# A change to a kernel

A Trainium2 kernel in Tile for eight cores. Each change is traced through the code before it is run; then its result is given, and at the end why.

## The inputs

From the reference program:

~~~python
D_MODEL = 2048
BATCH = 1
SEQ = 512
DEPTH = 1
D_MIX = D_MODEL
NSA_WIDTH = D_MIX // 2
NSA_HEAD_DIM = 64
NSA_HEADS = NSA_WIDTH // NSA_HEAD_DIM
NSA_KV_HEADS = 4
NSA_GROUP = NSA_HEADS // NSA_KV_HEADS
NSA_KV_WIDTH = NSA_KV_HEADS * NSA_HEAD_DIM
CMP_BLOCK = 32
CMP_STRIDE = 16
CMP_HIDDEN = 4 * NSA_HEAD_DIM
SEL_BLOCK = 64
SEL_TOP = 8
SEL_BONUS = 1.0e4
WINDOW = 512
Q_BLOCK = 128
HGRN_WIDTH = D_MIX - NSA_WIDTH
HGRN_HEAD_DIM = 128
HGRN_HEADS = HGRN_WIDTH // HGRN_HEAD_DIM
HGRN_CHUNK = 64
EPS = 1e-6
NEG_INF = -1e30
IN_SPLITS = [NSA_WIDTH] + [NSA_KV_WIDTH] * 6 + [3 * NSA_HEADS, NSA_WIDTH] + [HGRN_WIDTH] * 4
D_IN = sum(IN_SPLITS)
kernel_name = "hymba_nsa_hgrn2_layer"
_drawn_inputs = setup_float32
def setup_float32(seed: int = 0) -> dict:
    key = jax.random.key(0)
    ks = jax.random.split(key, 16)
    nrm = lambda k, shape, s: jax.random.normal(k, shape, dtype=jnp.float32) * s
    gain = lambda k, shape: 1.0 + nrm(k, shape, 0.02)
    return {
        "x": nrm(ks[0], (BATCH, SEQ, D_MODEL), 1.0),
        "norm_in": gain(ks[1], (DEPTH, D_MODEL)),
        "w_in": nrm(ks[2], (DEPTH, D_MODEL, D_IN), D_MODEL ** -0.5),
        "cmp_pe_k": nrm(ks[3], (DEPTH, CMP_BLOCK, NSA_HEAD_DIM), 0.1),
        "cmp_w1_k": nrm(ks[4], (DEPTH, CMP_BLOCK * NSA_HEAD_DIM, CMP_HIDDEN), (CMP_BLOCK * NSA_HEAD_DIM) ** -0.5),
        "cmp_w2_k": nrm(ks[5], (DEPTH, CMP_HIDDEN, NSA_HEAD_DIM), CMP_HIDDEN ** -0.5),
        "cmp_pe_v": nrm(ks[6], (DEPTH, CMP_BLOCK, NSA_HEAD_DIM), 0.1),
        "cmp_w1_v": nrm(ks[7], (DEPTH, CMP_BLOCK * NSA_HEAD_DIM, CMP_HIDDEN), (CMP_BLOCK * NSA_HEAD_DIM) ** -0.5),
        "cmp_w2_v": nrm(ks[8], (DEPTH, CMP_HIDDEN, NSA_HEAD_DIM), CMP_HIDDEN ** -0.5),
        "lower_bounds": nrm(ks[9], (DEPTH + 1, HGRN_WIDTH), 0.1),
        "nsa_out_norm": gain(ks[10], (DEPTH, NSA_WIDTH)),
        "hgrn_out_norm": gain(ks[11], (DEPTH, HGRN_WIDTH)),
        "w_out": nrm(ks[12], (DEPTH, D_MIX, D_MODEL), D_MIX ** -0.5),
        "final_norm": gain(ks[13], (D_MODEL,)),
    }
def setup_float32(seed=0):
    import zlib
    import numpy as np
    out = dict(_drawn_inputs(seed))
    spreads = {}
    factors = {'norm_in': 2.769,
     'cmp_pe_k': 8.0,
     'nsa_out_norm': 32.608,
     'hgrn_out_norm': 31.459,
     'final_norm': 7.692,
     'cmp_pe_v': 4.57}
    for name, (base, spread) in spreads.items():
        noise = np.random.default_rng([zlib.crc32(name.encode()), seed]).standard_normal(out[name].shape)
        drawn = base * np.exp(spread * noise) if base else spread * noise
        out[name] = __import__('jax').numpy.asarray(drawn.astype(out[name].dtype))
    for name, factor in factors.items():
        out[name] = (out[name] * factor).astype(out[name].dtype)
    return out
def setup_inputs():
    return {k: jnp.asarray(v).astype(jnp.bfloat16) for k, v in setup_float32(0).items()}
~~~

## The kernel

This version passes the check below. Lines that stand in the diff are not repeated here, as marked.

~~~python
import numpy as np
import ml_dtypes
import concourse.bass as bass
from concourse import mybir
BF = mybir.dt.bfloat16
F32 = mybir.dt.float32
ACT = mybir.ActivationFunctionType
ALU = mybir.AluOpType
AX = mybir.AxisListType
S = 512
D = 2048
NT = 4
NK = 16
NEG = -1e30
EPS = 1e-6
def input_shard_spec():
    return {}
def _consts():
    p = np.arange(128)[:, None]
    f = np.arange(128)[None, :]
    ident = (p == f).astype(np.float32)
    m1 = np.where(f > p, NEG, 0.0)
    m2 = np.where(p > f, NEG, 0.0)
    mc1 = np.full((128, NT, 32), NEG)
    n = np.arange(32)
    for i in range(NT):
        t = 128 * i + np.arange(128)
        ok = (16 * n[None, :] + 31 <= t[:, None]) & (n[None, :] < 31)
        mc1[:, i, :] = np.where(ok, 0.0, NEG)
    mc2 = np.full((128, 512), NEG)
    t = np.arange(512)
    for nn in range(31):
        mc2[nn] = np.where(t >= 16 * nn + 31, 0.0, NEG)
    hm = np.zeros((128, 8, 128))
    for l in range(7):
        L = 1 << l
# ... lines 37 to 44 stand in the diff
    for b in range(2):
        a = pos[:, 512 * b:512 * (b + 1)]
        a[0] = s
        a[1] = s
        a[2 + 2 * b] = 1.0
        a[3 + 2 * b] = 1.0
    a = pos[:, 1024:]
    ce = 16.0 * np.arange(31) + 31 - 256
    a[0, :31] = ce
    a[1, :31] = ce
    a[6, :31] = 1.0
    a[7, :31] = 1.0
    return pos.astype(ml_dtypes.bfloat16)
def _slopes():
# ... lines 59 to 107 stand in the diff
        wT1 = sb.tile([128, NK, 128], BF, name="wT1")
        wT2 = sb.tile([128, NK, 128], BF, name="wT2")
        wT3 = sb.tile([128, NK, 128], BF, name="wT3")
        wT4 = sb.tile([128, NK, 128], BF, name="wT4")
# ... lines 112 to 150 stand in the diff
        for a in range(2):
# ... lines 152 to 167 stand in the diff
        fA = sb.tile([128, 1], F32, name="fA")
        fnB = sb.tile([128, 1], F32, name="fnB")
# ... lines 170 to 182 stand in the diff
        nc.vector.tensor_scalar(rstd[:], ss[:], 1.0 / D, EPS, op0=ALU.mult, op1=ALU.add)
        rpow(rstd[:], rstd[:])
        hrstd = sb.tile([128, NT], F32, name="hrstd")
        nc.vector.tensor_scalar(hrstd[:], rstd[:], 0.5, None, op0=ALU.mult)
# ... lines 187 to 201 stand in the diff
                nc.tensor.matmul(rb[:, i * 128:(i + 1) * 128], lhsT=rh[:, q, i:i + 1].to_broadcast([128, 128]),
                                 rhs=ident, start=(q == 0), stop=(q == 1))
        rbc = sb.tile([128, S], F32, name="rbc")
        nc.vector.tensor_copy(rbc[:], rb[:])
        def projT(w):
            b = bank()
            for k in range(NK):
                nc.tensor.matmul(b[:], lhsT=w[:, k, :], rhs=hT[:, k, :], start=(k == 0), stop=(k == NK - 1))
            return b
        def projN(w, n, i):
            b = bank()
            for k in range(NK):
# ... lines 214 to 226 stand in the diff
        b = projT(wT3)
        qaug = [sb.tile([128, S], BF, name=f"qaug{h}") for h in range(2)]
# ... lines 229 to 248 stand in the diff
        nc.vector.tensor_copy(hb[:], hid3[:, :, 31:32])
        u = sb.tile([128, 4, 31], F32, name="u")
        nc.vector.tensor_tensor(u[:], hid3[:, :, 0:31], hb[:].to_broadcast([128, 4, 31]), op=ALU.add)
        u2 = sb.tile([128, 4, 31], F32, name="u2")
        nc.vector.tensor_tensor(u2[:], u[:], u[:], op=ALU.mult)
        nc.vector.tensor_scalar(u2[:], u2[:], 0.044715, 1.0, op0=ALU.mult, op1=ALU.add)
# ... lines 255 to 261 stand in the diff
            nc.tensor.matmul(kcp[:, 0:31], lhsT=w2[:, hh, :], rhs=ge[:, hh, 0:31], start=(hh == 0), stop=(hh == 1))
        nc.vector.tensor_scalar(kcaug[0:64, 0:31], kcp[0:64, 0:31], 0.5, None, op0=ALU.mult)
        vcp = bank("pm")
        for hh in range(2):
# ... lines 266 to 333 stand in the diff
            for h in range(nh):
# ... lines 335 to 375 stand in the diff
                nc.tensor.matmul(sc[:, h * 128:(h + 1) * 128], lhsT=kcaug[0:72, :], rhs=qaug[h][0:72, ti], start=True, stop=False)
                nc.tensor.matmul(sc[:, h * 128:(h + 1) * 128], lhsT=ident, rhs=mc2[:, ti], start=False, stop=True)
            nc.scalar.activation(pc[:].rearrange("p h t -> p (h t)"), sc[:, 0:256], ACT.Exp)
            ob = bank("ob")
            o3 = ob[:, 0:390].rearrange("p (h b d) -> p h b d", h=2, b=3)
            for h in range(2):
                nc.tensor.matmul(o3[:, h, 2, :], lhsT=pc[:, h, :], rhs=vcaug[:], start=True, stop=True)
                for a in range(2):
                    st = bank("st")
                    for j in range(i + 1):
                        nc.tensor.matmul(st[:, j * 128:(j + 1) * 128], lhsT=kaug[a][0:72, j * 128:(j + 1) * 128],
                                         rhs=qaug[h][0:72, ti], start=True, stop=(j < i))
                    nc.tensor.matmul(st[:, i * 128:n], lhsT=ident, rhs=m2, start=False, stop=True)
                    pT = wk.tile([128, 512], BF, name="pT", tag="pT")
                    nc.scalar.activation(pT[:, 0:n], st[:, 0:n], ACT.Exp)
                    for j in range(i + 1):
                        nc.tensor.matmul(o3[:, h, a, :], lhsT=pT[:, j * 128:(j + 1) * 128], rhs=vaug[a][:, j, :],
                                         start=(j == 0), stop=(j == i))
            sc6 = wk.tile([128, 2, 3], F32, name="sc6", tag="sc6")
            nc.vector.tensor_scalar(sc6[:], o3[:, :, :, 64], 1e-30, None, op0=ALU.max)
            nc.vector.reciprocal(sc6[:], sc6[:])
            g3 = gt[:, i, :].rearrange("p (h b) -> p h b", h=2)
            nc.vector.tensor_tensor(sc6[:, :, 0:2], sc6[:, :, 0:2], g3[:, :, 1:3], op=ALU.mult)
            nc.vector.tensor_tensor(sc6[:, :, 2:3], sc6[:, :, 2:3], g3[:, :, 0:1], op=ALU.mult)
            oc = wk.tile([128, 2, 64], F32, name="oc", tag="oc")
            for h in range(2):
                nc.vector.tensor_scalar(oc[:, h, :], o3[:, h, 0, 0:64], sc6[:, h, 0:1], None, op0=ALU.mult)
                for bb in (1, 2):
# ... lines 404 to 477 stand in the diff
~~~

## The check

Each version is built for the chip and then run in the instruction-level simulator with its race detector on. The run must end, and the outputs must be finite and agree with the reference within bounds. A version can fail by a data race, a semaphore race, a deadlock, NaN or inf, wrong values, a read of memory that it has not written, or a refusal by the build. The simulator fills memory that was never written with NaN and refuses most reads of bytes that still belong to an earlier tile. Tile gives a tile its slot at its first write; tiles of one tag take their slots in the order in which the code first writes them, while other ready work may be reordered; a deadlock over slots is found when the kernel is built. The race detector takes semaphore waits and drains, with what follows from them, as order. Queue order serves between TensorE's matmuls and transposes, except in the row-tile case below; on another engine it does not order a compute instruction's write after an earlier compute instruction's read, whatever the distance. It also counts as data races, when nothing orders them, two engines on one PSUM bank and 32-partition quadrant, reads included; two matmuls from different row tiles of one tiling mode into one bank and quadrant; and two Pool instructions in which different Q7 cores both read or both write the same 16 partitions, the cores being counted from each operand's start partition. A wait on an engine's compute instruction covers its earlier compute instructions. Most reads of SBUF or PSUM bytes last written under another tensor's name are refused, padding included.

## Change 1, to the kernel above

~~~diff
--- before.py
+++ after.py
@@ -37,8 +37,8 @@
         same = (p // (2 * L)) == (f // (2 * L))
         hm[:, l, :] = same & ((p % (2 * L)) < L) & ((f % (2 * L)) >= L)
     hm[:, 7, :] = ident
-    c = np.concatenate([ident, m1, m2, mc1.reshape(128, -1), mc2, hm.reshape(128, -1)], axis=1)
-    return c.astype(ml_dtypes.bfloat16)
+    c = np.concatenate([m1, m2, mc1.reshape(128, -1), mc2, hm.reshape(128, -1)], axis=1)
+    return ident.astype(ml_dtypes.bfloat16), c.astype(ml_dtypes.bfloat16)
 def _augc():
     pos = np.zeros((8, 512 * 2 + 128), np.float32)
     s = np.arange(512) - 256.0
@@ -59,49 +59,50 @@
     s = (2.0 ** (-8.0 * np.arange(1, 17) / 16)).astype(np.float32)
     hi = s.astype(ml_dtypes.bfloat16)
     lo = (s - hi.astype(np.float32)).astype(ml_dtypes.bfloat16)
-    out = np.zeros((8, 2, 32), ml_dtypes.bfloat16)
+    out = np.zeros((8, NT, 2, 32), ml_dtypes.bfloat16)
     for c in range(8):
         for h in range(2):
-            out[c, h, 0] = hi[2 * c + h]
-            out[c, h, 1] = lo[2 * c + h]
-    return out.reshape(8, 64)
+            out[c, :, h, 0] = hi[2 * c + h]
+            out[c, :, h, 1] = lo[2 * c + h]
+    return out.reshape(8, NT * 64)
 def kernel(tc, ins, outs):
     nc = tc.nc
     pid = nc.sync.partition_id()
     grp = pid // 2
+    apid = nc.scalar.partition_id()
     sp = nc.sync
+    aq = nc.scalar
     w_in = ins["w_in"][0]
-    cdram = nc.inline_tensor(_consts(), name="cpack")
+    GRP = [list(range(8))]
+    idn, cpk = _consts()
+    idram = nc.inline_tensor(idn, name="ipack")
+    cdram = nc.inline_tensor(cpk, name="cpack")
     adram = nc.inline_tensor(_augc(), name="apack")
     sdram = nc.inline_tensor(_slopes(), name="spack")
     with tc.sbuf_pool(name="sb", bufs=1) as sb, tc.sbuf_pool(name="wk", bufs=3) as wk, \
             tc.psum_pool(name="ps", bufs=1) as ps:
-        NB = {"pj": 2, "lg": 2, "st": 2, "ob": 1, "pm": 1}
-        def bank(tag="pj", dt=F32):
+        NB = {"mm": 3, "st": 2, "ob": 2, "pm": 1}
+        def bank(tag="mm", dt=F32):
             return ps.tile([128, 512 if dt == F32 else 1024], dt, name=tag, tag=tag, bufs=NB[tag])
-        mhalf = sb.tile([128, 4], F32, name="mhalf")
+        mhalf = sb.tile([128, 8], F32, name="mhalf")
         nc.gpsimd.memset(mhalf[:], -0.5)
         def rpow(dst, src):
             nc.gpsimd.tensor_tensor(dst, src, mhalf[:, 0:src.shape[1]], op=ALU.pow)
+        identt = sb.tile([128, 128], BF, name="identt")
+        ident = identt[:]
+        aq.dma_start(out=ident, in_=idram[:, :])
+        rows = sb.tile([128, 128], BF, name="rows")
+        nc.vector.memset(rows[:], 0.0)
+        aq.dma_start(out=rows[0:16, :], in_=ins["norm_in"][0].rearrange("(k p) -> k p", p=128))
+        aq.dma_start(out=rows[96:98, :], in_=ins["lower_bounds"][:, bass.ds(apid * 128, 128)])
+        aq.dma_start(out=rows[98:99, :], in_=ins["nsa_out_norm"][:, bass.ds(apid * 128, 128)])
+        aq.dma_start(out=rows[99:100, :], in_=ins["hgrn_out_norm"][:, bass.ds(apid * 128, 128)])
+        aq.dma_start(out=rows[32:48, :], in_=ins["cmp_pe_k"][0].rearrange("(j h) d -> j (h d)", h=2))
+        aq.dma_start(out=rows[64:80, :], in_=ins["cmp_pe_v"][0].rearrange("(j h) d -> j (h d)", h=2))
         xt = sb.tile([128, NT, D], BF, name="xt", tag="xt")
         x2 = ins["x"][0].rearrange("(i p) d -> p i d", p=128)
         for i in range(NT):
             sp.dma_start(out=xt[:, i, :], in_=x2[:, i, :])
-        cp = sb.tile([128, 128 * 3 + 128 + 512 + 1024], BF, name="cp")
-        nc.scalar.dma_start(out=cp[:], in_=cdram[:, :])
-        ident = cp[:, 0:128]
-        m1 = cp[:, 128:256]
-        m2 = cp[:, 256:384]
-        mc1 = cp[:, 384:512].rearrange("p (i n) -> p i n", i=NT)
-        mc2 = cp[:, 512:1024]
-        hm = cp[:, 1024:2048].rearrange("p (l t) -> p l t", l=8)
-        rows = sb.tile([128, 128], BF, name="rows")
-        nc.vector.memset(rows[:], 0.0)
-        nc.scalar.dma_start(out=rows[0:16, :], in_=ins["norm_in"][0].rearrange("(k p) -> k p", p=128))
-        nc.scalar.dma_start(out=rows[32:48, :], in_=ins["cmp_pe_k"][0].rearrange("(j h) d -> j (h d)", h=2))
-        nc.scalar.dma_start(out=rows[64:80, :], in_=ins["cmp_pe_v"][0].rearrange("(j h) d -> j (h d)", h=2))
-        lbo = nc.scalar.partition_id()
-        nc.scalar.dma_start(out=rows[96:98, :], in_=ins["lower_bounds"][:, bass.ds(lbo * 128, 128)])
         def wload(tile, c0, off, n):
             sp.dma_start(out=tile[:, :, c0:c0 + n],
                          in_=w_in[:, bass.ds(off, n)].rearrange("(k p) c -> p k c", p=128))
@@ -112,39 +113,41 @@
         wT5 = sb.tile([128, NK, 128], BF, name="wT5")
         wN1 = sb.tile([128, NK, 262], BF, name="wN1")
         wN2 = sb.tile([128, NK, 256], BF, name="wN2")
-        wload(wT1, 0, grp * 64 + 1024, 64)
-        wload(wT1, 64, grp * 64 + 1280, 64)
+        wload(wT5, 0, pid * 128 + 4656, 128)
+        wload(wT4, 0, pid * 128 + 3632, 128)
         wload(wT2, 0, grp * 64 + 1536, 64)
         wload(wT2, 64, grp * 64 + 2048, 64)
         wload(wT3, 0, pid * 128, 128)
-        wload(wT5, 0, pid * 128 + 4656, 128)
-        wload(wT4, 0, pid * 128 + 3632, 128)
+        maug = sb.tile([128, NT, 64], BF, name="maug")
+        sp.dma_start(out=maug[:].rearrange("p i c -> p (i c)"), in_=sdram[bass.ds(pid, 1), :].to_broadcast([128, NT * 64]))
+        maug4 = maug[:].rearrange("p i (h c) -> p i h c", h=2)
+        kaug = [sb.tile([128, 512], BF, name=f"kaug{b}") for b in range(2)]
+        kcaug = sb.tile([128, 128], BF, name="kcaug")
+        nc.gpsimd.memset(kcaug[0:64, :], 0.0)
+        sp.dma_start(out=kaug[0][64:72, :], in_=adram[:, 0:512])
+        sp.dma_start(out=kaug[1][64:72, :], in_=adram[:, 512:1024])
+        sp.dma_start(out=kcaug[64:72, :], in_=adram[:, 1024:1152])
+        wload(wT1, 0, grp * 64 + 1024, 64)
+        wload(wT1, 64, grp * 64 + 1280, 64)
+        cp = sb.tile([128, 128 * 2 + 128 + 512 + 1024], BF, name="cp")
+        sp.dma_start(out=cp[:], in_=cdram[:, :])
+        m1 = cp[:, 0:128]
+        m2 = cp[:, 128:256]
+        mc1 = cp[:, 256:384].rearrange("p (i n) -> p i n", i=NT)
+        mc2 = cp[:, 384:896]
+        hm = cp[:, 896:1920].rearrange("p (l t) -> p l t", l=8)
         wload(wN1, 0, grp * 64 + 1792, 64)
         wload(wN1, 64, grp * 64 + 2304, 64)
         wload(wN1, 128, pid * 6 + 2560, 6)
         wload(wN1, 134, pid * 128 + 2608, 128)
-        w1k = sb.tile([128, NK, 256], BF, name="w1k")
-        w1v = sb.tile([128, NK, 256], BF, name="w1v")
-        sp.dma_start(out=w1k[:], in_=ins["cmp_w1_k"][0].rearrange("(k p) c -> p k c", p=128))
-        sp.dma_start(out=w1v[:], in_=ins["cmp_w1_v"][0].rearrange("(k p) c -> p k c", p=128))
-        wload(wN2, 0, pid * 128 + 5680, 128)
-        wload(wN2, 128, pid * 128 + 6704, 128)
+        w1 = sb.tile([128, 2, NK, 256], BF, name="w1", tag="w1")
+        sp.dma_start(out=w1[:, 0], in_=ins["cmp_w1_k"][0].rearrange("(k p) c -> p k c", p=128))
+        sp.dma_start(out=w1[:, 1], in_=ins["cmp_w1_v"][0].rearrange("(k p) c -> p k c", p=128))
         w2 = sb.tile([128, 2, 128], BF, name="w2")
         sp.dma_start(out=w2[:, :, 0:64], in_=ins["cmp_w2_k"][0].rearrange("(k p) c -> p k c", p=128))
         sp.dma_start(out=w2[:, :, 64:128], in_=ins["cmp_w2_v"][0].rearrange("(k p) c -> p k c", p=128))
-        gbc = sb.tile([128, 2, 128], BF, name="gbc")
-        sp.dma_start(out=gbc[:, 0, :], in_=ins["nsa_out_norm"][:, bass.ds(pid * 128, 128)].to_broadcast([128, 128]))
-        sp.dma_start(out=gbc[:, 1, :], in_=ins["hgrn_out_norm"][:, bass.ds(pid * 128, 128)].to_broadcast([128, 128]))
-        maug = sb.tile([128, NT, 64], BF, name="maug")
-        for i in range(NT):
-            sp.dma_start(out=maug[:, i, :], in_=sdram[bass.ds(pid, 1), :].to_broadcast([128, 64]))
-        maug4 = maug[:].rearrange("p i (h c) -> p i h c", h=2)
-        kaug = [sb.tile([128, 512], BF, name=f"kaug{b}") for b in range(2)]
-        kcaug = sb.tile([128, 128], BF, name="kcaug")
-        nc.vector.memset(kcaug[0:64, :], 0.0)
-        sp.dma_start(out=kaug[0][64:72, :], in_=adram[:, 0:512])
-        sp.dma_start(out=kaug[1][64:72, :], in_=adram[:, 512:1024])
-        sp.dma_start(out=kcaug[64:72, :], in_=adram[:, 1024:1152])
+        wload(wN2, 0, pid * 128 + 5680, 128)
+        wload(wN2, 128, pid * 128 + 6704, 128)
         wo = sb.tile([128, NK, 256], BF, name="wo")
         wod = ins["w_out"][0].rearrange("(a r p) c -> p r a c", a=2, p=128)
         wo4 = wo[:].rearrange("p (r a) c -> p r a c", a=2)
@@ -152,16 +155,18 @@
             sp.dma_start(out=wo4[:, :, a, :], in_=wod[:, :, a, bass.ds(pid * 256, 256)])
         xres = sb.tile([128, NT, 256], BF, name="xres")
         sp.dma_start(out=xres[:], in_=x2[:, :, bass.ds(pid * 256, 256)])
-        fbc = sb.tile([128, D], BF, name="fbc")
-        sp.dma_start(out=fbc[:], in_=ins["final_norm"][None, :].to_broadcast([128, D]))
+        fbc = sb.tile([128, 256], BF, name="fbc")
+        sp.dma_start(out=fbc[:], in_=ins["final_norm"][None, bass.ds(pid * 256, 256)].to_broadcast([128, 256]))
         pr = bank("pm", BF)
         nc.tensor.transpose(pr[:, 0:128], rows[:], ident)
         cols = sb.tile([128, 128], BF, name="cols")
         nc.vector.tensor_copy(cols[:], pr[:, 0:128])
-        gcol = sb.tile([128, 16], F32, name="gcol")
-        nc.vector.tensor_copy(gcol[:], cols[:, 0:16])
+        gcol = sb.tile([128, 16, 1], F32, name="gcol")
+        nc.vector.tensor_copy(gcol[:, :, 0], cols[:, 0:16])
         dl = sb.tile([128, 1], F32, name="dl")
         nc.vector.tensor_tensor(dl[:], cols[:, 96:97], cols[:, 97:98], op=ALU.subtract)
+        ogn = sb.tile([128, 2], F32, name="ogn")
+        nc.vector.tensor_copy(ogn[:], cols[:, 98:100])
         thl = sb.tile([128, 1], F32, name="thl")
         nc.scalar.activation(thl[:], dl[:], ACT.Tanh, scale=0.5)
         fB = sb.tile([128, 1], F32, name="fB")
@@ -170,13 +175,26 @@
         nc.vector.tensor_scalar(fB[:], thl[:], -0.25, 0.25, op0=ALU.mult, op1=ALU.add)
         nc.vector.tensor_scalar(fA[:], fB[:], -1.0, 1.0, op0=ALU.mult, op1=ALU.add)
         nc.vector.tensor_scalar(fnB[:], fB[:], -1.0, None, op0=ALU.mult)
+        hT = sb.tile([128, NK, S], BF, name="hT", tag="hT")
         ss = sb.tile([128, NT], F32, name="ss")
         for i in range(NT):
-            if i % 2 == 0:
-                jk = wk.tile([128, D], BF, name="junk", tag="junk", bufs=2)
+            ti = slice(i * 128, (i + 1) * 128)
+            for g in range(2):
+                pt = bank("st" if g else "mm", BF)
+                for k in range(8):
+                    kk = 8 * g + k
+                    nc.tensor.transpose(pt[:, k * 128:(k + 1) * 128], xt[:, i, kk * 128:(kk + 1) * 128], ident)
+                nd = 4 if g else 8
+                nc.vector.tensor_tensor(hT[:, 8 * g:8 * g + nd, ti], pt[:, 0:nd * 128].rearrange("p (k t) -> p k t", t=128),
+                                        gcol[:, 8 * g:8 * g + nd, :].to_broadcast([128, nd, 128]), op=ALU.mult)
+                for k in range(nd, 8):
+                    nc.scalar.activation(hT[:, 8 * g + k, ti], pt[:, k * 128:(k + 1) * 128], ACT.Copy,
+                                         scale=gcol[:, 8 * g + k, :])
+        for i in range(NT):
+            jk = wk.tile([128, D], BF, name="junk", tag="junk", bufs=2)
+            if i < 3:
                 nc.scalar.activation(jk[:], xt[:, i, :], ACT.Square, accum_out=ss[:, i:i + 1])
             else:
-                jk = wk.tile([128, D], BF, name="junk", tag="junk", bufs=2)
                 nc.vector.scalar_tensor_tensor(jk[:], xt[:, i, :], 1.0, xt[:, i, :], op0=ALU.mult, op1=ALU.mult,
                                                accum_out=ss[:, i:i + 1])
         rstd = sb.tile([128, NT], F32, name="rstd")
@@ -187,15 +205,6 @@
         rh = sb.tile([128, 2, NT], BF, name="rh")
         nc.vector.tensor_copy(rh[:, 0, :], rstd[:])
         nc.vector.tensor_tensor(rh[:, 1, :], rstd[:], rh[:, 0, :], op=ALU.subtract)
-        hT = sb.tile([128, NK, S], BF, name="hT", tag="hT")
-        for k in range(NK):
-            pt = bank("pj" if k % 2 else "st", BF)
-            for i in range(NT):
-                nc.tensor.transpose(pt[:, i * 128:(i + 1) * 128], xt[:, i, k * 128:(k + 1) * 128], ident)
-            if k % 2 == 0:
-                nc.vector.tensor_scalar(hT[:, k, :], pt[:, 0:512], gcol[:, k:k + 1], None, op0=ALU.mult)
-            else:
-                nc.scalar.activation(hT[:, k, :], pt[:, 0:512], ACT.Copy, scale=gcol[:, k:k + 1])
         rb = bank("pm")
         for i in range(NT):
             for q in range(2):
@@ -214,13 +223,32 @@
                 nc.tensor.matmul(b[:, 0:n], lhsT=hT[:, k, i * 128:(i + 1) * 128], rhs=w[:, k, :],
                                  start=(k == 0), stop=(k == NK - 1))
             return b
-        kcv = [sb.tile([128, S], BF, name=f"kcv{b}") for b in range(2)]
-        b = projT(wT1)
-        for a in range(2):
-            src = b[64 * a:64 * a + 64, :]
-            r = rbc[64 * a:64 * a + 64, :]
-            nc.vector.tensor_tensor(kcv[a][0:64, :], src, r, op=ALU.mult)
-            nc.vector.tensor_tensor(kcv[a][64:128, 0:511], src[:, 1:512], r[:, 1:512], op=ALU.mult)
+        Ks, Qs = [], []
+        for l in range(9):
+            kb = sb.tile([128, S], BF, name=f"kb{l}")
+            qb = sb.tile([128, S], BF, name=f"qb{l}")
+            if 0 < l < 7:
+                nc.gpsimd.memset(kb[:], 0.0)
+            if l < 7:
+                nc.gpsimd.memset(qb[:], 0.0)
+            Ks.append(kb)
+            Qs.append(qb)
+        b = projT(wT5)
+        fz = sb.tile([128, S], F32, name="fz")
+        nc.vector.tensor_tensor(fz[:], b[:], rbc[:], op=ALU.mult)
+        th = sb.tile([128, S], F32, name="th")
+        nc.scalar.activation(th[:], fz[:], ACT.Tanh, scale=0.5)
+        ff = sb.tile([128, S], F32, name="ff")
+        nc.vector.tensor_scalar(ff[:], th[:], fB[:], fA[:], op0=ALU.mult, op1=ALU.add)
+        KS = sb.tile([128, S], F32, name="KS")
+        nc.gpsimd.tensor_scalar(KS[:], th[:], fnB[:], fB[:], op0=ALU.mult, op1=ALU.add)
+        b = projT(wT4)
+        qh = sb.tile([128, S], F32, name="qh")
+        nc.vector.tensor_tensor(qh[:], b[:], rbc[:], op=ALU.mult)
+        QP = sb.tile([128, S], F32, name="QP")
+        nc.vector.tensor_tensor(QP[:], qh[:], ff[:], op=ALU.mult)
+        qhb = sb.tile([128, S], BF, name="qhb")
+        nc.scalar.activation(qhb[:], qh[:], ACT.Copy)
         b = projT(wT2)
         for a in range(2):
             nc.vector.tensor_tensor(kaug[a][0:64, :], b[64 * a:64 * a + 64, :], rbc[64 * a:64 * a + 64, :], op=ALU.mult)
@@ -229,20 +257,106 @@
         for h in range(2):
             nc.vector.scalar_tensor_tensor(qaug[h][0:64, :], b[64 * h:64 * h + 64, :], 0.125,
                                            rbc[64 * h:64 * h + 64, :], op0=ALU.mult, op1=ALU.mult)
-        for i in range(NT):
+        def augrows(nr):
             pm = bank("pm", BF)
-            nc.tensor.transpose(pm[0:64, 0:128], maug[:, i, :], ident)
+            for i in range(NT):
+                nc.tensor.transpose(pm[0:64, i * 128:(i + 1) * 128], maug[:, i, :], ident)
             for h in range(2):
-                nc.vector.tensor_copy(qaug[h][64:66, i * 128:(i + 1) * 128], pm[32 * h:32 * h + 2, 0:128])
+                nc.vector.tensor_copy(qaug[h][64:64 + nr, :], pm[32 * h:32 * h + nr, 0:512])
+        augrows(2)
+        kcv = [sb.tile([128, S], BF, name=f"kcv{b}") for b in range(2)]
+        b = projT(wT1)
+        for a in range(2):
+            src = b[64 * a:64 * a + 64, :]
+            r = rbc[64 * a:64 * a + 64, :]
+            nc.vector.tensor_tensor(kcv[a][0:64, :], src, r, op=ALU.mult)
+            nc.vector.tensor_tensor(kcv[a][64:128, 0:511], src[:, 1:512], r[:, 1:512], op=ALU.mult)
+        T = ff
+        for l in range(9):
+            L = 1 << l
+            nb = S // (2 * L)
+            q3 = QP[:].rearrange("p (b h t) -> p b h t", h=2, t=L)
+            k3 = KS[:].rearrange("p (b h t) -> p b h t", h=2, t=L)
+            qd = Qs[l][:].rearrange("p (b h t) -> p b h t", h=2, t=L)
+            kd = Ks[l][:].rearrange("p (b h t) -> p b h t", h=2, t=L)
+            nc.scalar.activation(qd[:, :, 1, :], q3[:, :, 1, :], ACT.Copy)
+            if l == 0:
+                nc.scalar.activation(Ks[0][:], KS[:], ACT.Copy)
+            else:
+                nc.scalar.activation(kd[:, :, 0, :], k3[:, :, 0, :], ACT.Copy)
+            if l == 8:
+                break
+            t3 = T[:, 0:2 * nb].rearrange("p (b h) -> p b h", h=2)
+            nc.vector.tensor_tensor(q3[:, :, 1, :], q3[:, :, 1, :], t3[:, :, 0:1].to_broadcast([128, nb, L]), op=ALU.mult)
+            nc.gpsimd.tensor_tensor(k3[:, :, 0, :], k3[:, :, 0, :], t3[:, :, 1:2].to_broadcast([128, nb, L]), op=ALU.mult)
+            T2 = sb.tile([128, nb], F32, name=f"T{l}")
+            nc.vector.tensor_tensor(T2[:], t3[:, :, 0], t3[:, :, 1], op=ALU.mult)
+            T = T2
+        nm = sb.tile([128, NT, 2, 3], F32, name="nm")
+        for i in range(NT):
+            ti = slice(i * 128, (i + 1) * 128)
+            n = (i + 1) * 128
+            for h in range(2):
+                for a in range(2):
+                    lg = bank()
+                    nc.tensor.matmul(lg[:, 0:n], lhsT=qaug[h][0:66, ti], rhs=kaug[a][0:66, 0:n], start=True, stop=False)
+                    nc.tensor.matmul(lg[:, i * 128:n], lhsT=ident, rhs=m1, start=False, stop=True)
+                    nc.vector.tensor_reduce(nm[:, i, h, a:a + 1], lg[:, 0:n], axis=AX.X, op=ALU.max)
+        A7 = {}
+        for c in (1, 3):
+            bk = bank("st")
+            nc.tensor.matmul(bk[:, 0:128], lhsT=Ks[7][:, (c - 1) * 128:c * 128], rhs=Qs[7][:, c * 128:(c + 1) * 128], start=True, stop=True)
+            a7 = sb.tile([128, 128], BF, name=f"a7{c}")
+            nc.scalar.activation(a7[:], bk[:, 0:128], ACT.Copy)
+            A7[c] = a7
+        A8 = []
+        for s in range(2):
+            bk = bank("st")
+            nc.tensor.matmul(bk[:, 0:256], lhsT=Ks[8][:, s * 128:(s + 1) * 128], rhs=Qs[8][:, 256:512], start=True, stop=True)
+            a8 = sb.tile([128, 256], BF, name=f"a8{s}")
+            nc.scalar.activation(a8[:], bk[:, 0:256], ACT.Copy)
+            A8.append(a8)
+        AM = []
+        for c in range(NT):
+            cs = slice(c * 128, (c + 1) * 128)
+            am = sb.tile([128, 8, 128], BF, name=f"am{c}")
+            for g in range(2):
+                bk = bank("st")
+                for l4 in range(4):
+                    l = g * 4 + l4
+                    kk = Ks[0] if l == 7 else Ks[l]
+                    qq = qhb if l == 7 else Qs[l]
+                    nc.tensor.matmul(bk[:, l4 * 128:(l4 + 1) * 128], lhsT=kk[:, cs], rhs=qq[:, cs], start=True, stop=True)
+                nc.vector.tensor_tensor(am[:, g * 4:(g + 1) * 4, :], bk[:].rearrange("p (l t) -> p l t", l=4),
+                                        hm[:, g * 4:(g + 1) * 4, :], op=ALU.mult)
+            AM.append(am)
+        vaug = [sb.tile([128, NT, 65], BF, name=f"vaug{a}") for a in range(2)]
+        for a in range(2):
+            nc.gpsimd.memset(vaug[a][:, :, 64:65], 1.0)
+        sza = sb.tile([128, NT, 128], F32, name="sza")
+        gt = sb.tile([128, NT, 6], F32, name="gt")
+        szh = sb.tile([128, NT, 128], F32, name="szh")
+        vh = sb.tile([128, NT, 128], BF, name="vh")
+        def silu(dst, src, i):
+            tz = wk.tile([128, 128], F32, name="tz", tag="tz")
+            nc.scalar.activation(tz[:], src, ACT.Tanh, scale=hrstd[:, i:i + 1])
+            nc.vector.scalar_tensor_tensor(dst, tz[:], 1.0, src, op0=ALU.add, op1=ALU.mult)
+        for i in range(NT):
+            b = projN(wN1, 262, i)
+            for a in range(2):
+                nc.scalar.activation(vaug[a][:, i, 0:64], b[:, 64 * a:64 * a + 64], ACT.Copy, scale=rstd[:, i:i + 1])
+            nc.scalar.activation(gt[:, i, :], b[:, 128:134], ACT.Tanh, scale=hrstd[:, i:i + 1])
+            silu(sza[:, i, :], b[:, 134:262], i)
+        nc.vector.tensor_scalar(gt[:], gt[:], 0.5, 0.5, op0=ALU.mult, op1=ALU.add)
         hid = bank("ob")
-        for a, w1 in ((0, w1k), (1, w1v)):
+        for a in range(2):
             for hh in range(2):
                 o = (a * 2 + hh) * 32
                 for j in range(NK):
-                    nc.tensor.matmul(hid[:, o:o + 31], lhsT=w1[:, j, hh * 128:(hh + 1) * 128],
+                    nc.tensor.matmul(hid[:, o:o + 31], lhsT=w1[:, a, j, hh * 128:(hh + 1) * 128],
                                      rhs=kcv[a][:, 2 * j:2 * j + 481:16], start=(j == 0), stop=(j == NK - 1))
                 for j in range(NK):
-                    nc.tensor.matmul(hid[:, o + 31:o + 32], lhsT=w1[:, j, hh * 128:(hh + 1) * 128],
+                    nc.tensor.matmul(hid[:, o + 31:o + 32], lhsT=w1[:, a, j, hh * 128:(hh + 1) * 128],
                                      rhs=cols[:, 32 + 32 * a + j:32 + 32 * a + j + 1], start=(j == 0), stop=(j == NK - 1))
         hb = sb.tile([128, 4, 1], F32, name="hb")
         hid3 = hid[:, 0:128].rearrange("p (a n) -> p a n", a=4)
@@ -255,7 +369,7 @@
         nc.vector.tensor_tensor(u2[:], u2[:], u[:], op=ALU.mult)
         nc.scalar.activation(u2[:], u2[:], ACT.Tanh, scale=0.7978845608028654)
         ge = sb.tile([128, 4, 128], BF, name="ge")
-        nc.vector.memset(ge[:], 0.0)
+        nc.gpsimd.memset(ge[:], 0.0)
         nc.vector.scalar_tensor_tensor(ge[:, :, 0:31], u2[:], 1.0, u[:], op0=ALU.add, op1=ALU.mult)
         kcp = bank("pm")
         for hh in range(2):
@@ -266,68 +380,28 @@
             nc.tensor.matmul(vcp[:, 0:64], lhsT=ge[:, 2 + hh, :], rhs=w2[:, hh, 64:128], start=(hh == 0), stop=(hh == 1))
         vcaug = sb.tile([128, 65], BF, name="vcaug")
         nc.vector.tensor_scalar(vcaug[:, 0:64], vcp[:, 0:64], 0.5, None, op0=ALU.mult)
-        nc.vector.memset(vcaug[:, 64:65], 1.0)
-        b = projT(wT5)
-        fz = sb.tile([128, S], F32, name="fz")
-        nc.vector.tensor_tensor(fz[:], b[:], rbc[:], op=ALU.mult)
-        th = sb.tile([128, S], F32, name="th")
-        nc.scalar.activation(th[:], fz[:], ACT.Tanh, scale=0.5)
-        ff = sb.tile([128, S], F32, name="ff")
-        nc.vector.tensor_scalar(ff[:], th[:], fB[:], fA[:], op0=ALU.mult, op1=ALU.add)
-        KS = sb.tile([128, S], F32, name="KS")
-        nc.vector.tensor_scalar(KS[:], th[:], fnB[:], fB[:], op0=ALU.mult, op1=ALU.add)
-        b = projT(wT4)
-        qh = sb.tile([128, S], F32, name="qh")
-        nc.vector.tensor_tensor(qh[:], b[:], rbc[:], op=ALU.mult)
-        QP = sb.tile([128, S], F32, name="QP")
-        nc.vector.tensor_tensor(QP[:], qh[:], ff[:], op=ALU.mult)
-        qhb = sb.tile([128, S], BF, name="qhb")
-        nc.scalar.activation(qhb[:], qh[:], ACT.Copy)
-        Ks, Qs = [], []
-        T = ff
-        for l in range(9):
-            L = 1 << l
-            kb = sb.tile([128, S], BF, name=f"kb{l}")
-            qb = sb.tile([128, S], BF, name=f"qb{l}")
-            nc.scalar.activation(kb[:], KS[:], ACT.Copy)
-            nc.gpsimd.tensor_copy(qb[:], QP[:])
-            Ks.append(kb)
-            Qs.append(qb)
-            if l == 8:
-                break
-            nb = S // (2 * L)
-            q3 = QP[:].rearrange("p (b h t) -> p b h t", h=2, t=L)
-            k3 = KS[:].rearrange("p (b h t) -> p b h t", h=2, t=L)
-            t3 = T[:, 0:2 * nb].rearrange("p (b h) -> p b h", h=2)
-            nc.vector.tensor_tensor(q3[:, :, 1, :], q3[:, :, 1, :], t3[:, :, 0:1].to_broadcast([128, nb, L]), op=ALU.mult)
-            nc.vector.tensor_tensor(k3[:, :, 0, :], k3[:, :, 0, :], t3[:, :, 1:2].to_broadcast([128, nb, L]), op=ALU.mult)
-            T2 = sb.tile([128, nb], F32, name=f"T{l}")
-            nc.vector.tensor_tensor(T2[:], t3[:, :, 0], t3[:, :, 1], op=ALU.mult)
-            T = T2
-        vaug = [sb.tile([128, NT, 65], BF, name=f"vaug{a}") for a in range(2)]
-        for a in range(2):
-            nc.vector.memset(vaug[a][:, :, 64:65], 1.0)
-        sza = sb.tile([128, NT, 128], F32, name="sza")
-        gt = sb.tile([128, NT, 6], F32, name="gt")
-        szh = sb.tile([128, NT, 128], F32, name="szh")
-        vh = sb.tile([128, NT, 128], BF, name="vh")
-        def silu(dst, src, i, gain):
-            tz = wk.tile([128, 128], F32, name="tz", tag="tz")
-            nc.scalar.activation(tz[:], src, ACT.Tanh, scale=hrstd[:, i:i + 1])
-            nc.vector.scalar_tensor_tensor(tz[:], tz[:], 1.0, src, op0=ALU.add, op1=ALU.mult)
-            nc.vector.scalar_tensor_tensor(dst, tz[:], hrstd[:, i:i + 1], gain, op0=ALU.mult, op1=ALU.mult)
-        for i in range(NT):
-            b = projN(wN1, 262, i)
-            for a in range(2):
-                nc.scalar.activation(vaug[a][:, i, 0:64], b[:, 64 * a:64 * a + 64], ACT.Copy, scale=rstd[:, i:i + 1])
-            nc.scalar.activation(gt[:, i, :], b[:, 128:134], ACT.Tanh, scale=hrstd[:, i:i + 1])
-            silu(sza[:, i, :], b[:, 134:262], i, gbc[:, 0, :])
-        nc.vector.tensor_scalar(gt[:], gt[:], 0.5, 0.5, op0=ALU.mult, op1=ALU.add)
+        nc.gpsimd.memset(vcaug[:, 64:65], 1.0)
+        lgc = bank("st")
+        for i in range(NT):
+            for h in range(2):
+                o = (i * 2 + h) * 32
+                nc.tensor.matmul(lgc[:, o:o + 32], lhsT=qaug[h][0:66, i * 128:(i + 1) * 128], rhs=kcaug[0:66, 0:32],
+                                 start=True, stop=False)
+                nc.tensor.matmul(lgc[:, o:o + 32], lhsT=ident, rhs=mc1[:, i, :], start=False, stop=True)
+        nc.vector.tensor_reduce(nm[:, :, :, 2], lgc[:, 0:256].rearrange("p (a n) -> p a n", n=32), axis=AX.X, op=ALU.max)
+        nc.vector.tensor_scalar(nm[:, :, :, 2], nm[:, :, :, 2], -1e28, None, op0=ALU.max)
+        nm2 = nm[:].rearrange("p i h b -> p (i h) b")
+        mv = maug[:].rearrange("p i (h c) -> p (i h) c", h=2)[:, :, 2:8].rearrange("p a (b c) -> p a b c", c=2)
+        nc.vector.tensor_scalar(mv[:, :, :, 0], nm2, -1.0, None, op0=ALU.mult)
+        tm = sb.tile([128, 8, 3], F32, name="tm")
+        nc.vector.scalar_tensor_tensor(tm[:], nm2, -1.0, mv[:, :, :, 0], op0=ALU.mult, op1=ALU.subtract)
+        nc.vector.tensor_copy(mv[:, :, :, 1], tm[:])
+        augrows(8)
         for i in range(NT):
             b = projN(wN2, 256, i)
             nc.scalar.activation(vh[:, i, :], b[:, 0:128], ACT.Copy, scale=rstd[:, i:i + 1])
-            silu(szh[:, i, :], b[:, 128:256], i, gbc[:, 1, :])
-        mixT = sb.tile([128, 2, S], BF, name="mixT")
+            silu(szh[:, i, :], b[:, 128:256], i)
+        mixT = [sb.tile([128, 2, 128], BF, name=f"mixT{i}") for i in range(NT)]
         def headnorm_store(o, sz, nh, w, kind, i):
             sq = wk.tile([128, nh, w], F32, name="sq", tag="sq")
             st = wk.tile([128, 2], F32, name="st", tag="st")
@@ -335,41 +409,28 @@
                 nc.scalar.activation(sq[:, h, :], o[:, h, :], ACT.Square, accum_out=st[:, h:h + 1])
             nc.vector.tensor_scalar(st[:, 0:nh], st[:, 0:nh], 1.0 / w, EPS, op0=ALU.mult, op1=ALU.add)
             rpow(st[:, 0:nh], st[:, 0:nh])
+            nc.gpsimd.tensor_tensor(st[:, 0:nh], st[:, 0:nh], hrstd[:, i:i + 1].to_broadcast([128, nh]), op=ALU.mult)
             mx = wk.tile([128, 128], BF, name="mx", tag="mx")
             for h in range(nh):
                 nc.vector.scalar_tensor_tensor(mx[:, h * w:(h + 1) * w], o[:, h, :], st[:, h:h + 1],
                                                sz[:, h * w:(h + 1) * w], op0=ALU.mult, op1=ALU.mult)
             pm = bank("pm", BF)
             nc.tensor.transpose(pm[:, 0:128], mx[:], ident)
-            nc.vector.tensor_copy(mixT[:, kind, i * 128:(i + 1) * 128], pm[:, 0:128])
-        nm = sb.tile([128, NT, 2, 3], F32, name="nm")
-        lgc = bank("lg")
-        for i in range(NT):
-            for h in range(2):
-                o = (i * 2 + h) * 32
-                nc.tensor.matmul(lgc[:, o:o + 32], lhsT=qaug[h][0:66, i * 128:(i + 1) * 128], rhs=kcaug[0:66, 0:32],
-                                 start=True, stop=False)
-                nc.tensor.matmul(lgc[:, o:o + 32], lhsT=ident, rhs=mc1[:, i, :], start=False, stop=True)
-        nc.vector.tensor_reduce(nm[:, :, :, 2], lgc[:, 0:256].rearrange("p (a n) -> p a n", n=32), axis=AX.X, op=ALU.max)
-        nc.vector.tensor_scalar(nm[:, :, :, 2], nm[:, :, :, 2], -1e28, None, op0=ALU.max)
-        for i in range(NT):
+            nc.vector.tensor_scalar(mixT[i][:, kind, :], pm[:, 0:128], ogn[:, kind:kind + 1], None, op0=ALU.mult)
+        def hgrn(c):
+            ob = bank("ob")
+            mms = [(AM[c][:, l, :], vh[:, c, :]) for l in range(8)]
+            if c in A7:
+                mms.append((A7[c][:], vh[:, c - 1, :]))
+            if c >= 2:
+                for s in range(2):
+                    mms.append((A8[s][:, (c - 2) * 128:(c - 1) * 128], vh[:, s, :]))
+            for q, (l_, r_) in enumerate(mms):
+                nc.tensor.matmul(ob[:, 0:128], lhsT=l_, rhs=r_, start=(q == 0), stop=(q == len(mms) - 1))
+            headnorm_store(ob[:, 0:128].rearrange("p (h w) -> p h w", h=1), szh[:, c, :], 1, 128, 1, c)
+        def attend(i):
             ti = slice(i * 128, (i + 1) * 128)
             n = (i + 1) * 128
-            for h in range(2):
-                for a in range(2):
-                    lg = bank("lg")
-                    nc.tensor.matmul(lg[:, 0:n], lhsT=qaug[h][0:66, ti], rhs=kaug[a][0:66, 0:n], start=True, stop=False)
-                    nc.tensor.matmul(lg[:, i * 128:n], lhsT=ident, rhs=m1, start=False, stop=True)
-                    nc.vector.tensor_reduce(nm[:, i, h, a:a + 1], lg[:, 0:n], axis=AX.X, op=ALU.max)
-            mv = maug4[:, i, :, 2:8].rearrange("p h (b c) -> p h b c", c=2)
-            nc.vector.tensor_scalar(mv[:, :, :, 0], nm[:, i], -1.0, None, op0=ALU.mult)
-            tm = wk.tile([128, 2, 3], F32, name="tm", tag="tm")
-            nc.vector.scalar_tensor_tensor(tm[:], nm[:, i], -1.0, mv[:, :, :, 0], op0=ALU.mult, op1=ALU.subtract)
-            nc.vector.tensor_copy(mv[:, :, :, 1], tm[:])
-            pm = bank("pm", BF)
-            nc.tensor.transpose(pm[0:64, 0:128], maug[:, i, :], ident)
-            for h in range(2):
-                nc.vector.tensor_copy(qaug[h][64:72, ti], pm[32 * h:32 * h + 8, 0:128])
             pc = wk.tile([128, 2, 128], BF, name="pc", tag="pc")
             sc = bank("st")
             for h in range(2):
@@ -404,74 +465,50 @@
                     nc.vector.scalar_tensor_tensor(oc[:, h, :], o3[:, h, bb, 0:64], sc6[:, h, bb:bb + 1], oc[:, h, :],
                                                    op0=ALU.mult, op1=ALU.add)
             headnorm_store(oc, sza[:, i, :], 2, 64, 0, i)
-        A7 = {}
-        for c in (1, 3):
-            bk = bank()
-            nc.tensor.matmul(bk[:, 0:128], lhsT=Ks[7][:, (c - 1) * 128:c * 128], rhs=Qs[7][:, c * 128:(c + 1) * 128], start=True, stop=True)
-            a7 = sb.tile([128, 128], BF, name=f"a7{c}")
-            nc.scalar.activation(a7[:], bk[:, 0:128], ACT.Copy)
-            A7[c] = a7
-        A8 = []
-        for s in range(2):
-            bk = bank()
-            nc.tensor.matmul(bk[:, 0:256], lhsT=Ks[8][:, s * 128:(s + 1) * 128], rhs=Qs[8][:, 256:512], start=True, stop=True)
-            a8 = sb.tile([128, 256], BF, name=f"a8{s}")
-            nc.scalar.activation(a8[:], bk[:, 0:256], ACT.Copy)
-            A8.append(a8)
-        for c in range(NT):
-            cs = slice(c * 128, (c + 1) * 128)
-            am = wk.tile([128, 8, 128], BF, name="am", tag="am")
-            for g in range(2):
-                bk = bank("lg")
-                for l4 in range(4):
-                    l = g * 4 + l4
-                    kk = Ks[0] if l == 7 else Ks[l]
-                    qq = qhb if l == 7 else Qs[l]
-                    nc.tensor.matmul(bk[:, l4 * 128:(l4 + 1) * 128], lhsT=kk[:, cs], rhs=qq[:, cs], start=True, stop=True)
-                nc.vector.tensor_tensor(am[:, g * 4:(g + 1) * 4, :], bk[:].rearrange("p (l t) -> p l t", l=4),
-                                        hm[:, g * 4:(g + 1) * 4, :], op=ALU.mult)
-            ob = bank("ob")
-            mms = [(am[:, l, :], vh[:, c, :]) for l in range(8)]
-            if c in A7:
-                mms.append((A7[c][:], vh[:, c - 1, :]))
-            if c >= 2:
-                for s in range(2):
-                    mms.append((A8[s][:, (c - 2) * 128:(c - 1) * 128], vh[:, s, :]))
-            for q, (l_, r_) in enumerate(mms):
-                nc.tensor.matmul(ob[:, 0:128], lhsT=l_, rhs=r_, start=(q == 0), stop=(q == len(mms) - 1))
-            headnorm_store(ob[:, 0:128].rearrange("p (h w) -> p h w", h=1), szh[:, c, :], 1, 128, 1, c)
-        mall = sb.tile([128, 8, 2 * S], BF, name="mall", tag="hT")
-        with tc.collective(replica_groups=[list(range(8))], shared_outs=[mall[:]], sems=1) as cc:
-            (recv,) = cc.sems
-            inc = cc.remote_dma_broadcast_einops(mall[:], mixT[:].rearrange("p a t -> p (a t)"), remote_sem=recv,
-                                                 repeat="R p f -> S p R f")
-            cc.wait_inc(recv, inc, acquire=[mall[:]])
-        y = sb.tile([128, NT, 256], BF, name="y")
-        for i in range(NT):
-            b = bank()
-            for k in range(NK):
-                r, a = k // 2, k % 2
-                nc.tensor.matmul(b[:, 0:256], lhsT=mall[:, r, a * S + i * 128:a * S + (i + 1) * 128], rhs=wo[:, k, :],
-                                 start=(k == 0), stop=(k == NK - 1))
-            nc.vector.tensor_tensor(y[:, i, :], b[:, 0:256], xres[:, i, :], op=ALU.add)
-        yall = sb.tile([128, 8, NT * 256], BF, name="yall", tag="xt")
-        with tc.collective(replica_groups=[list(range(8))], shared_outs=[yall[:]], sems=1) as cc:
-            (recv,) = cc.sems
-            inc = cc.remote_dma_broadcast_einops(yall[:], y[:].rearrange("p i c -> p (i c)"), remote_sem=recv,
-                                                 repeat="R p f -> S p R f")
-            cc.wait_inc(recv, inc, acquire=[yall[:]])
-        y4 = yall[:].rearrange("p r (i c) -> p i r c", i=NT)
-        f3 = fbc[:].rearrange("p (r c) -> p r c", r=8)
+        mall = sb.tile([128, NT, 8, 256], BF, name="mall", tag="w1")
+        yall = sb.tile([128, NT, 8, 258], BF, name="yall", tag="xt2")
         out2 = outs[0][0].rearrange("(i p) d -> p i d", p=128)
-        for i in range(NT):
-            sf = wk.tile([128, 1], F32, name="sf", tag="sf")
-            jk = wk.tile([128, 8, 256], BF, name="junk", tag="junk", bufs=2)
-            if i % 2 == 0:
-                nc.scalar.activation(jk[:], y4[:, i], ACT.Square, accum_out=sf[:])
-            else:
-                nc.vector.scalar_tensor_tensor(jk[:], y4[:, i], 1.0, y4[:, i], op0=ALU.mult, op1=ALU.mult, accum_out=sf[:])
-            nc.vector.tensor_scalar(sf[:], sf[:], 1.0 / D, EPS, op0=ALU.mult, op1=ALU.add)
-            rpow(sf[:], sf[:])
-            of = wk.tile([128, 8, 256], BF, name="of", tag="of", bufs=2)
-            nc.vector.scalar_tensor_tensor(of[:], y4[:, i], sf[:], f3, op0=ALU.mult, op1=ALU.mult)
-            sp.dma_start(out=out2[:, i, :], in_=of[:].rearrange("p r c -> p (r c)"))
+        order = [3, 2, 1, 0]
+        with tc.collective(replica_groups=GRP, shared_outs=[mall[:], yall[:]], sems=8) as cc:
+            def gather_mixed(i):
+                inc = cc.remote_dma_broadcast_einops(mall[:, i], mixT[i][:].rearrange("p a t -> p (a t)"),
+                                                     remote_sem=cc.sems[i], repeat="R p f -> S p R f")
+                cc.wait_inc(cc.sems[i], inc, acquire=[mall[:, i]])
+            def project(i):
+                b = bank()
+                for k in range(NK):
+                    r, a = k // 2, k % 2
+                    nc.tensor.matmul(b[:, 0:256], lhsT=mall[:, i, r, a * 128:(a + 1) * 128], rhs=wo[:, k, :],
+                                     start=(k == 0), stop=(k == NK - 1))
+                y = wk.tile([128, 256], F32, name="y", tag="y", bufs=2)
+                nc.vector.tensor_tensor(y[:], b[:, 0:256], xres[:, i, :], op=ALU.add)
+                ys = wk.tile([128, 258], BF, name="ys", tag="ys", bufs=4)
+                sfp = wk.tile([128, 1], F32, name="sfp", tag="sfp", bufs=2)
+                jy = wk.tile([128, 256], BF, name="jy", tag="jy", bufs=2)
+                nc.scalar.activation(jy[:], y[:], ACT.Square, accum_out=sfp[:])
+                nc.gpsimd.tensor_copy(ys[:, 256:257], sfp[:])
+                nc.gpsimd.tensor_tensor(ys[:, 257:258], sfp[:], ys[:, 256:257], op=ALU.subtract)
+                nc.vector.tensor_tensor(ys[:, 0:256], y[:], fbc[:], op=ALU.mult)
+                inc = cc.remote_dma_broadcast_einops(yall[:, i], ys[:], remote_sem=cc.sems[4 + i],
+                                                     repeat="R p f -> S p R f")
+                cc.wait_inc(cc.sems[4 + i], inc, acquire=[yall[:, i]])
+            def finish(i):
+                sf = wk.tile([128, 1], F32, name="sf", tag="sf")
+                nc.vector.tensor_reduce(sf[:], yall[:, i, :, 256:258], axis=AX.XY, op=ALU.add)
+                nc.vector.tensor_scalar(sf[:], sf[:], 1.0 / D, EPS, op0=ALU.mult, op1=ALU.add)
+                rpow(sf[:], sf[:])
+                of = wk.tile([128, 8, 256], BF, name="of", tag="junk", bufs=2)
+                nc.vector.tensor_scalar(of[:], yall[:, i, :, 0:256], sf[:], None, op0=ALU.mult)
+                sp.dma_start(out=out2[:, i, :], in_=of[:].rearrange("p r c -> p (r c)"))
+            for i in order:
+                hgrn(i)
+            for q, i in enumerate(order):
+                attend(i)
+                gather_mixed(i)
+                if q >= 1:
+                    project(order[q - 1])
+                if q >= 2:
+                    finish(order[q - 2])
+            project(order[3])
+            finish(order[2])
+            finish(order[3])
~~~

### Trace

1. Hunks in order.
 - `_consts` returns `ident` separately; the pack is 1920 columns. `_slopes` repeats over NT.
 - Bank tags become mm 3, st 2, ob 2, pm 1. `mhalf` widens. `rows` gains two gain rows at 98 and 99. Loads are reordered; `w1k` and `w1v` become one `w1`; `gbc` goes; `fbc` shrinks to 256 columns.
 - `gcol` becomes 3-D, `ogn` is new, the `hT` transposes are regrouped eight to a bank.
 - HGRN levels move up, with half-written `Ks`/`Qs` and Pool memsets. `augrows` covers all four row tiles in one bank. `nm` and `AM` are computed early; `silu` loses its gain and one `hrstd`.
 - `headnorm_store` applies `hrstd` on Pool and `ogn` after the transpose; `mixT` is four tiles.
 - One collective with 8 semaphores replaces two; `mall` takes tag `w1`, `yall` takes tag `xt2`; the final norm sum travels as two extra columns.

2. Constant pack: m1 128 + m2 128 + mc1 128 + mc2 512 + hm 1024 = 1920, equal to the tile's `128 * 2 + 128 + 512 + 1024`. Slices 0:128, 128:256, 256:384, 384:896 and 896:1920 follow that order. `ident` comes from `idram` into `identt`. The slopes are `[8, 256]` with (i, h, c) order, which is the layout of `maug` flattened as `p (i c)`.

3. PSUM count: 3 + 2 + 2 + 1 = 8 tiles of 2 KiB, and the Trainium skill's PSUM page gives 8 banks. The printed `bank` calls use only mm, st, ob, pm or the default. The bf16 `pt` holds 8 × 128 × 2 = 2048 bytes, one bank exactly.

4. `hT` loop. i=0, g=0: tag mm, nd=8, one Vector product into `hT[:, 0:8, 0:128]`, and `range(8, 8)` is empty. g=1: tag st, nd=4, Vector writes blocks 8..11, ScalarE writes 12..15. i=3 ends at columns 384:512, so all of hT is written. Do Vector and ScalarE meet in the g=1 bank? They read disjoint columns of one bank, which the skill's PSUM page calls a collision even for two reads. Both go through the same tile `pt`, and Tile serializes same-bank pairs of two engines within a tensor. The operand `gcol[:, 8:12, :]` is [128, 4, 1] fp32 in SBUF, and only one Vector input lies in PSUM. Legal.

5. Rows 98 and 99 are loaded after the `rows` memset and before the transpose. `cols[:, 98:100]` therefore holds nsa and hgrn gains per channel, and `ogn[:, kind]` has kind 0 = nsa, 1 = hgrn. In `headnorm_store` the partition after the transpose is the channel, so the scalar is on the right axis.

6. Half-written `Ks`/`Qs`: is an unwritten half read? For l=0, Ks[0] is copied whole and Qs[0] is memset. For l=1..6 both are memset first, and `hm` keeps only key half 0 and query half 1, which are the written halves. For l=7, L=128: Ks[7] is written at 0:128 and 256:384; the reads are c=1 → 0:128 and c=3 → 256:384. Qs[7] is written at 128:256 and 384:512; the reads are the same ranges. For l=8, Ks[8] has 0:256, read at s=0,1; Qs[8] has 256:512, read there. In AM, l=7 takes `Ks[0]` and `qhb`. No NaN enters.

7. Level recurrence: the ACT copies of q3 and k3 precede the multiplications, as the old copies did. The K multiply is on Pool, SBUF only, all operands starting at partition 0, so each Q7 core stays on its own 16 partitions. `KS` on Pool reads `th` with [128,1] fp32 scalars. Ordering against Vector and ScalarE accesses of KS, QP and T goes through tracked tiles.

8. `augrows(2)`: four transposes fill `pm[0:64, 0:512]`; rows 0:2 and 32:34 go to `qaug[h][64:66, :]`. The early `lg` matmuls read `qaug[0:66]` and `kaug[0:66]`; kaug rows 64:72 come from the `adram` loads. Rows 66:72 of qaug are first read in `attend`, after `augrows(8)`. The `mv` view merges i (step 64) and h (step 32) into 8 steps of 32, matching `nm2` [128, 8, 3]. nm columns 0 and 1 come from the `lg` loop and column 2 from `lgc`; all precede `mv`. `kcaug` rows 0:64 are memset, 0:31 filled, 64:72 loaded before `lgc`.

9. `silu` now gives (tanh+1)·src. The factor 0.5·rstd returns in `st` times `hrstd[:, i:i+1].to_broadcast([128, nh])`, after `rpow`, so the head norm itself is not disturbed. One more bf16 rounding arises at mixT, of relative size 2^-8, as others here.

10. Accumulation groups: in `attend`, ob's groups (h,2), (h,0), (h,1) follow one another on the PE. Here a `start` therefore clears bits for finished groups only. In `st`, the last `start` is at j=i and the m2 matmul accumulates on exactly that block. `lgc` pairs also close before the next opens.

11. SBUF space in bytes. Large sb tiles: xt 16384, wT1–5 20480, wN1 8384, wN2 8192, w1/mall 16384, wo 8192, hT 16384, yall 4·8·258·2 = 16512, Ks/Qs 18432, six fp32 HGRN tiles plus qhb 13312, am 8192, cp 3840. Remaining sb tiles total about 27500. wk is about 23800, with `of` sharing `junk`. The sum is near 206000 against about 212992 usable. It fits, some 7 KiB spare.

12. `mall` in w1's slot: can a peer write it while w1 is still read? Both are 16384 bytes, and the last w1 reads are the `hid` matmuls. `shared_outs=[mall[:], yall[:]]` declares the buffers, and a collective has ready signals that peers wait for. The old kernel put mall over hT in the same manner, but that alone closes nothing; the tag's release dependency on all accessors of w1 does, since the slot is given only after it. `yall` has its own tag, so no earlier tile is involved.

13. Semaphores: order 3, 2, 1, 0. `gather_mixed(i)` uses `cc.sems[i]` once and `project(i)` uses `cc.sems[4 + i]` once, eight distinct semaphores, each with one wait of its own `inc`. A fast peer's next broadcast cannot fill another wait's count.

14. Hang check: trips are q=0: attend 3, gather 3; q=1: attend 2, gather 2, project 3; q=2: attend 1, gather 1, project 2, finish 3; q=3: attend 0, gather 0, project 1, finish 2; then project 0, finish 1, finish 0. `order[2]` is 1 and `order[3]` is 0, so every tile is finished. All cores send before they wait on that index. `ys` has 4 slots for 4 uses, `y` 2 with tracked release. The ob and pm slots free after each headnorm. No cycle appears.

15. Shapes: `mall[:, i]` is [128, 8, 256] from a [128, 256] source; the read `mall[:, i, r, a*128:...]` matches (a t). `yall[:, i]` is [128, 8, 258]. Column 256 is bf16(sum), 257 the remainder, both written by Pool on the same partitions. `finish` sums 16 values into fp32 `sf`, so no low-precision output. `fbc` covers columns pid·256, the core's own y columns. y stays fp32 for the square, so the sum is accurate.

16. Weighing: no fault was found. The riskiest access is the peers' write to `mall` in w1's slot; it is closed by the `shared_outs` declaration and the slot release after the `hid` matmuls. What remains is how the collective treats ordinary work inside its block and sliced `acquire`, which the Trainium skill does not say. The forecast is a pass.

Verdict before the run: it passes the check (chance of passing: 79 in 100).

### Result

The version passed the check.

## Why change 1 passed

A near version produced NaN or inf:

~~~text
concourse.bass_interp.WorkerFailure: Worker process crashed during simulation: 1 (exit code 1), 4 (exit code 1)
Worker 1 raised bass_rust.NonfiniteError: ys_1285 has 1 nan elements, 0.0030281007751937986%
(The other workers' errors are in this exception's `raised`, and on stderr.)
~~~

From that version to this one:

~~~diff
--- before.py
+++ after.py
@@ -484,6 +484,9 @@
                 nc.vector.tensor_tensor(y[:], b[:, 0:256], xres[:, i, :], op=ALU.add)
                 ys = wk.tile([128, 258], BF, name="ys", tag="ys", bufs=4)
+                sfp = wk.tile([128, 1], F32, name="sfp", tag="sfp", bufs=2)
                 jy = wk.tile([128, 256], BF, name="jy", tag="jy", bufs=2)
-                nc.scalar.activation(jy[:], y[:], ACT.Square, accum_out=ys[:, 256:258].bitcast(F32))
+                nc.scalar.activation(jy[:], y[:], ACT.Square, accum_out=sfp[:])
+                nc.gpsimd.tensor_copy(ys[:, 256:257], sfp[:])
+                nc.gpsimd.tensor_tensor(ys[:, 257:258], sfp[:], ys[:, 256:257], op=ALU.subtract)
                 nc.vector.tensor_tensor(ys[:, 0:256], y[:], fbc[:], op=ALU.mult)
                 inc = cc.remote_dma_broadcast_einops(yall[:, i], ys[:], remote_sem=cc.sems[4 + i],
@@ -492,5 +495,5 @@
             def finish(i):
                 sf = wk.tile([128, 1], F32, name="sf", tag="sf")
-                nc.vector.tensor_reduce(sf[:], yall[:, i].bitcast(F32)[:, :, 128], axis=AX.X, op=ALU.add)
+                nc.vector.tensor_reduce(sf[:], yall[:, i, :, 256:258], axis=AX.XY, op=ALU.add)
                 nc.vector.tensor_scalar(sf[:], sf[:], 1.0 / D, EPS, op0=ALU.mult, op1=ALU.add)
                 rpow(sf[:], sf[:])
~~~

The place where it could most easily have broken is the sum of squares that travels in the last two columns of the bf16 tile `ys`. ScalarE writes the fp32 sum to `sfp`. `nc.gpsimd.tensor_copy(ys[:, 256:257], sfp[:])` then stores it rounded to bf16, and the following `subtract` stores the remainder. Both are genuine bf16 numbers, finite whenever the sum is finite and does not round past the largest bf16 number. `finish` adds the 8 × 2 = 16 values of `yall[:, i, :, 256:258]` into fp32, so the sum keeps far more than bf16 precision.

The near version wrote the fp32 sum through `ys[:, 256:258].bitcast(F32)`. Seen as bf16, a finite fp32 number gives a finite upper half, but its lower half is arbitrary mantissa bits, and these can form the NaN pattern. The message reports 1 NaN in `ys_1285`, 0.00302810%: 1 of 128 × 258 = 33024. The element is not named, but the diff leaves the write of `ys[:, 0:256]` and all that feeds it as they were, and with the sum stored as two bf16 numbers the version passes. So the NaN lay in columns 256:258, and as the upper half of a finite sum is finite, it was a lower half.

The deciding rule comes from the message: the simulator tests the tile under its bf16 dtype. The reader's bitcast back to fp32 would have recovered the number, so harm on a chip is unlikely (not run).

The trace in hindsight. Step 15 comes nearest: "Column 256 is bf16(sum), 257 the remainder", with 16 values summed in fp32. It closes precision and the writers, but not the finiteness under the tile's dtype, which the near version broke. Step 16 ranks `mall` in w1's slot as riskiest instead.

Step 13's "each with one wait of its own `inc`" is false if `cc.wait_inc` is taken for the wait: here it executes nothing and holds no engine; this core's later accesses to the acquired slice of `mall` or `yall` wait. The eight counts remain distinct. Step 14's "All cores send before they wait on that index" still holds in code order, since the accesses that wait are written after the send of that index.

Step 16's doubt about ordinary work in the block and a sliced `acquire` is settled by the pass, for the simulator only. Step 12 leans on Tile's slot release for `mall`.

To carry over. When a change packs an fp32 value into a bf16 tile to send it along, check that each bf16 element is finite when read under the tile's own dtype; a rounded value plus a remainder is, a bitcast need not be.
